# A change to a kernel

A Trainium2 kernel in raw Bass. Each change is traced through the code before it is run; then its result is given, and at the end why.

## The inputs

From the reference program:

~~~python
D_MODEL = 1024
BATCH = 1
SEQ = 256
DEPTH = 2
CHUNK = 64
N_A_LAYERS = max(1, DEPTH // 2)
N_B_LAYERS = DEPTH - N_A_LAYERS
N_HEADS = 16
HEAD_DIM = D_MODEL // N_HEADS
Q_BLOCK = 128
CONV_K = 31
N_EXPERTS = 16
N_GROUPS = 4
EXPERTS_PER_GROUP = N_EXPERTS // N_GROUPS
TOP_K = 2
D_EXPERT = D_MODEL
MOE_BLOCK = 256
ALPHA = (2.0 * DEPTH) ** 0.25
BETA = (8.0 * DEPTH) ** -0.25
LN_EPS = 1e-5
kernel_name = "yoco_conformer_fox_grouped_moe_deepnorm"
_drawn_inputs = setup_inputs
def setup_inputs(seed: int = 0) -> dict:
    key = jax.random.key(seed)
    ks = jax.random.split(key, 32)
    D, H, F, E = D_MODEL, N_HEADS, D_EXPERT, N_EXPERTS
    f32 = jnp.float32
    def nrm(i, shape, scale):
        return jax.random.normal(ks[i], shape, f32) * scale
    w_kvf = jnp.concatenate([
        nrm(20, (D, D), D ** -0.5),
        nrm(21, (D, D), BETA * D ** -0.5),
        nrm(22, (D, H), 0.1 * D ** -0.5)], axis=1)
    return {
        "x": nrm(0, (BATCH, SEQ, D), 1.0),
        "c": nrm(1, (BATCH, D), 1.0),
        "w_ada": nrm(2, (DEPTH, D, 6 * D), 0.1 * D ** -0.5),
        "b_ada": nrm(3, (DEPTH, 6 * D), 0.01),
        "ln_mix_g": 1.0 + nrm(4, (DEPTH, D), 0.02),
        "ln_mix_b": nrm(5, (DEPTH, D), 0.02),
        "ln_ffn_g": 1.0 + nrm(6, (DEPTH, D), 0.02),
        "ln_ffn_b": nrm(7, (DEPTH, D), 0.02),
        "w_pw1": nrm(8, (N_A_LAYERS, D, 2 * D), D ** -0.5),
        "b_pw1": nrm(9, (N_A_LAYERS, 2 * D), 0.01),
        "w_dw": nrm(10, (N_A_LAYERS, CONV_K, 1, D), CONV_K ** -0.5),
        "b_dw": nrm(11, (N_A_LAYERS, D), 0.01),
        "conv_ln_g": 1.0 + nrm(12, (N_A_LAYERS, D), 0.02),
        "conv_ln_b": nrm(13, (N_A_LAYERS, D), 0.02),
        "w_pw2": nrm(14, (N_A_LAYERS, D, D), BETA * D ** -0.5),
        "b_pw2": nrm(15, (N_A_LAYERS, D), 0.01),
        "w_ada_kv": nrm(16, (D, 2 * D), 0.1 * D ** -0.5),
        "b_ada_kv": nrm(17, (2 * D,), 0.01),
        "w_kvf": w_kvf,
        "b_f": 1.0 + 4.0 * jax.random.uniform(ks[23], (H,), f32),
        "w_q": nrm(24, (N_B_LAYERS, D, D), D ** -0.5),
        "w_o": nrm(25, (N_B_LAYERS, D, D), BETA * D ** -0.5),
        "router_w": nrm(26, (D, E), D ** -0.5),
        "router_b": nrm(27, (E,), 0.01),
        "w_gate": nrm(28, (DEPTH, E, D, F), D ** -0.5),
        "w_up": nrm(29, (DEPTH, E, D, F), D ** -0.5),
        "w_down": nrm(30, (DEPTH, E, F, D), BETA * F ** -0.5),
    }
def setup_inputs(seed=0):
    import zlib
    import numpy as np
    out = dict(_drawn_inputs(seed))
    spreads = {}
    factors = {'b_pw1': 3.617, 'conv_ln_g': 3.615, 'b_ada_kv': 4.046}
    for name, (base, spread) in spreads.items():
        noise = np.random.default_rng([zlib.crc32(name.encode()), seed]).standard_normal(out[name].shape)
        drawn = base * np.exp(spread * noise) if base else spread * noise
        out[name] = __import__('jax').numpy.asarray(drawn.astype(out[name].dtype))
    for name, factor in factors.items():
        out[name] = (out[name] * factor).astype(out[name].dtype)
    return out
~~~

## The kernel

This version passes the check below. Parts that the changes do not touch are left out, as marked.

~~~python
# ... lines 1 to 3 stand in the diff
from concourse import mybir
F32 = mybir.dt.float32
I32 = mybir.dt.int32
ALU = mybir.AluOpType
ACT = mybir.ActivationFunctionType
# ... lines 9 to 16 stand in the diff
def trunk_kernel(nc, x, c, w_ada, b_ada, ln_mix_g, ln_mix_b, ln_ffn_g, ln_ffn_b,
                 w_pw1, b_pw1, w_dw, b_dw, conv_ln_g, conv_ln_b, w_pw2, b_pw2,
                 w_ada_kv, b_ada_kv, w_kvf, b_f, w_q, w_o,
                 router_w, router_b, w_gate, w_up, w_down, out):
    DEPTH, E, D, F = w_gate.shape
    SEQ = x.shape[1]
# ... lines 23 to 26 left out
    TT = SEQ // P
    KD = D // P
    KH = KD // 2
    HALF = D // 2
# ... lines 31 to 38 stand in the diff
    SHIFTED = SEQ + 4 * (FOURS - 1)
    ADA_G = 4
# ... lines 41 to 47 left out
    L_MOE0 = L_ADA1_G0 + ADA_G
    L_ADA1_G1 = L_MOE0 + 6 * E
    L_WK = L_ADA1_G1 + ADA_G
    L_WV = L_WK + 2
    L_WQ = L_WV + 2
# ... lines 53 to 61 stand in the diff
        return w.rearrange("(h p k) f -> h p k f", h=2, p=P)
    wide_ada = [[w_ada[l, :, g * 2048:(g + 1) * 2048].rearrange("(p j k) f -> j p k f", j=ADA_G, k=2)
# ... lines 64 to 72 left out
    gate_h = w_gate.rearrange("l e (h p k) f -> (l e) h p k f", h=2, p=P)
    up_h = w_up.rearrange("l e (h p k) f -> (l e) h p k f", h=2, p=P)
    down_h = w_down.rearrange("l e (h p k) f -> (l e) h p k f", h=2, p=P)
    ctx = ExitStack()
    with ctx:
        def sb(name, shape, dt=F32):
# ... lines 79 to 89 stand in the diff
        colv = sb("colv", [P, KD, NROWS])
# ... lines 91 to 96 left out
        ident = sb("ident", [P, P])
        before = sb("before", [P, P])
        upto = sb("upto", [P, P])
# ... lines 100 to 106 stand in the diff
        eps = sb("eps", [P, 1])
# ... lines 108 to 118 left out
        r_w = sb("r_w", [P, TT, E])
# ... lines 120 to 126 stand in the diff
        def part(n, **kw):
# ... lines 128 to 141 stand in the diff
        colrows = part(D)
        brow = part(D)
        SG = part(2 * SEQ, to="p (b t) -> p b t", b=2)
        crstd = part(SEQ)
        taps4 = CV[:, KD - 1, :].rearrange("p (g k m) -> p g k m", g=4, k=KD)
        at[0] = 0
# ... lines 148 to 153 left out
        nfc = part(SEQ)
        hflat = hs[:, :, :].rearrange("p t d -> p (t d)")
        PR = hflat[:, 0:1152].rearrange("p (b n) -> p b n", b=3)
        PRT = hflat[:, 1152:1920].rearrange("p (b n) -> p b n", b=2)
        at[0] = 3 * KD * SEQ
# ... lines 159 to 166 stand in the diff
        c_in = sem("c_in")
# ... lines 168 to 189 left out
        spread_used = sem("spread_used")
        h_ready = sem("h_ready")
# ... lines 192 to 208 left out
        logits_done = sem("logits_done")
# ... lines 210 to 213 left out
        routed = sem("routed")
        G_built = sem("G_built")
        GW_built = sem("GW_built")
        X_summed = sem("X_summed")
# ... lines 218 to 224 stand in the diff
        hhT_copied = sem("hhT_copied")
        GW_turned = sem("GW_turned")
        GWT_copied = sem("GWT_copied")
        down_done = sem("down_done")
        yb_copied = sem("yb_copied")
# ... lines 230 to 271 left out
        SPREADS0 = 10
# ... lines 273 to 287 stand in the diff
            def load_pair(index, w):
# ... lines 289 to 301 stand in the diff
            load_wide(L_ADA0_G1, wide_ada[0][1])
# ... lines 303 to 315 left out
        def _(pool):
# ... lines 317 to 319 left out
            pool.memset(ident[:, :], 0.0).then_inc(consts, 1)
            pool.memset(before[:, :], 1.0).then_inc(consts, 1)
            pool.memset(upto[:, :], 1.0).then_inc(consts, 1)
            pool.memset(cmask[:, :], 0.0).then_inc(consts, 1)
            pool.memset(ones[:, :], 1.0).then_inc(consts, 1)
# ... lines 325 to 332 stand in the diff
            pool.wait_ge(consts, 10)
            pool.affine_select(out=ident[:, :], in_=ident[:, :], compare_op=ALU.not_equal, fill=1.0, base=0,
                               pattern=[[1, P]], channel_multiplier=-1).then_inc(consts, 1)
            pool.affine_select(out=before[:, :], in_=before[:, :], compare_op=ALU.is_gt, fill=0.0, base=0,
                               pattern=[[1, P]], channel_multiplier=-1).then_inc(consts, 1)
            pool.affine_select(out=upto[:, :], in_=upto[:, :], compare_op=ALU.is_ge, fill=0.0, base=0,
                               pattern=[[1, P]], channel_multiplier=-1).then_inc(consts, 1)
# ... lines 340 to 354 left out
            for h in range(2):
                pool.dma_start(wf[:, KH * h:KH * (h + 1), :],
                              w_kvf[HALF * h:HALF * (h + 1), 2 * D:2 * D + HEADS].rearrange("(p k) e -> p k e", p=P)).then_inc(router_in, 16)
# ... lines 358 to 360 left out
            for i, f in enumerate(CONV_PE):
                if i >= 2:
                    pool.wait_ge(shift_used, 4 * (i - 1))
                for q in range(4):
# ... lines 365 to 373 stand in the diff
                for q in range(4):
                    src = w.rearrange("(g q n) -> q g n", g=n, q=4)[q:q + 1]
                    act.dma_start(tile[32 * q:32 * q + 1, :, :], src).then_inc(signal, 16)
            for t in range(TT):
                act.dma_start(xs[:, t, :], x[0, t * P:(t + 1) * P, :]).then_inc(x_in, 16)
# ... lines 379 to 398 left out
            def layer_norm_root():
                act.wait_ge(y_ready, norms[0] // TT + 1)
                for t in range(TT):
                    act.activation(hs[:, t, :], PS[:, 2 * t:2 * t + 2, :].rearrange("p b n -> p (b n)"),
                                   ACT.Copy).then_inc(y_read, 1)
# ... lines 404 to 407 left out
            def moe(l):
# ... lines 409 to 442 stand in the diff
            for f in range(KD):
# ... lines 444 to 510 left out
            for t in range(TT):
                act.wait_ge(x_done, t + 1)
                act.dma_start(out[0, t * P:(t + 1) * P, :], xs[:, t, :]).then_inc(out_done, 16)
            act.wait_ge(out_done, 16 * TT)
# ... lines 515 to 527 stand in the diff
                    ins.then_inc(half_free, owed[0])
                    owed[0] = 0
            def ada_load(index, j, bank):
                arrived(index + j)
                for kk in range(2):
# ... lines 533 to 547 left out
            spreads = [0]
# ... lines 549 to 559 left out
            def spread_mod(tile, v):
                def row(i):
                    q = 2 * (v % 2) + i
                    return 32 * q, tile[32 * q:32 * q + 1, v // 2, :]
                spread_row(row)
# ... lines 565 to 573 stand in the diff
                for b in range(4):
# ... lines 575 to 581 stand in the diff
            def project(index, banks, done=None, chunk_ready=None):
                for h in range(2):
                    arrived(index + h)
                    for kk in range(KH):
# ... lines 586 to 600 left out
            def project_T(index, banks, done):
                for h in range(2):
                    arrived(index + h)
                    for kk in range(KH):
                        k = KH * h + kk
                        for f in range(KD):
                            last = pe.matmul(PS[:, banks + f // 2, (f % 2) * SEQ:(f % 2 + 1) * SEQ],
                                             quarter(index + h, kk, KH)[:, f * P:(f + 1) * P], hT[:, k, :],
                                             start=(k == 0 and f % 2 == 0), stop=(k == KD - 1),
                                             skip_group_check=True)
# ... lines 611 to 624 left out
            def moe(index, l):
# ... lines 626 to 649 left out
                if l == 0:
# ... lines 651 to 767 stand in the diff
                last.then_inc(y_ready, 1)
            n_pe = ctx.enter_context(pe.register("blocks_pe"))
            pe.reg_mov(n_pe, 0)
            pe.wait_ge(consts, CONSTS)
# ... lines 772 to 780 left out
            for q in range(4):
                for s in range(4):
                    of_shift = colv[:, :, s:TAPS:4]
                    last = pe.matmul(PS[32 * s:32 * s + 32, 1, 64 * q:64 * (q + 1)].rearrange("p (k m) -> p k m", k=KD)[:, :, 0:of_shift.shape[2]],
                                     ident[:, 32 * q:32 * q + 32], of_shift, start=True, stop=True,
                                     tile_position=(0, 32 * s), skip_group_check=True)
# ... lines 787 to 952 left out
        def _(dve):
            chain = [0]
            def link(ins):
                chain[0] += 1
                ins.then_inc(dchain, 1)
                dve.wait_ge(dchain, chain[0])
            turned, adas, spreads, norms, ys = [0], [0], [0], [0], [0]
# ... lines 960 to 970 left out
            def spread_banks():
                n = spreads[0]
                dve.wait_ge(spread, n + 1)
                spreads[0] += 1
                b = 4 + 2 * (n % 2)
                return PS[:, b:b + 2, :].rearrange("p b n -> p (b n)")
            def with_row(dst, src, op, done=None):
                row = spread_banks()
                for t in range(TT):
                    last = dve.tensor_tensor(dst[:, t, :], src[:, t, :], row, op)
                    if done is not None:
                        last.then_inc(done, 1)
                if done is not None:
                    return
# ... lines 985 to 994 stand in the diff
            hn = [0]
            def close_sublayer(ada_next=None, done=None):
                ys[0] += 1
                row = spread_banks()
# ... lines 999 to 1029 left out
            def moe(l):
# ... lines 1031 to 1056 left out
                link(dve.tensor_tensor(r_wn[:, :, 0:E], r_w[:, :, :], r_s[:, :].unsqueeze(2).to_broadcast([P, TT, E]), ALU.mult))
                dve.wait_ge(pos_done, l + 1)
                dve.wait_ge(sel_ready, l + 1)
                link(dve.scalar_tensor_tensor(out=r_pos[:, :, 0:E],
# ... lines 1061 to 1068 stand in the diff
                link(dve.tensor_scalar(blocks_i[:, :], r_n[:, :], 1.0, None, ALU.max))
# ... lines 1070 to 1123 stand in the diff
            dve.wait_ge(c_acted, 1)
            dve.tensor_copy(crep[:, :, :], cact[:, :].unsqueeze(2).to_broadcast([P, KD, 32])).then_inc(c_spread, 1)
# ... lines 1126 to 1139 left out
            for step, f, *taps in DVE_STEPS:
# ... lines 1141 to 1146 left out
                first, count = taps
                first = (first,) if isinstance(first, int) else first
                for i in range(count):
                    for fc, j0 in zip(f, first):
# ... lines 1151 to 1155 left out
                        else:
                            dve.wait_ge(dchain, tap_done[fc])
                            ins = dve.scalar_tensor_tensor(out=CV[:, fc, :], in0=U[:, fc, j:j + SEQ],
# ... lines 1159 to 1238 left out
def kernel(**inputs):
# ... lines 1240 to 1245 left out
    for name in _INS:
        a = _np.ascontiguousarray(inputs[name])
        arrays[f"in_{name}_dram"] = a
        args.append(nc.dram_tensor(f"in_{name}_dram", a.shape, _mybir.dt.from_np(a.dtype), kind="ExternalInput").ap())
    shape = arrays["in_x_dram"].shape
    args.append(nc.dram_tensor("out_0_dram", shape, _mybir.dt.float32, kind="ExternalOutput").ap())
# ... lines 1252 to 1254 left out
~~~

## The check

Each version is built for the chip and then run in the instruction-level simulator with its race detector on. The run must end, and the outputs must be finite and agree with the reference within bounds. A version can fail by a data race, a semaphore race, a deadlock, NaN or inf, wrong values, a read of memory that it has not written, or a refusal by the build. The simulator fills memory that was never written with NaN and refuses most reads of bytes that still belong to an earlier tile. The race detector takes semaphore waits and drains, with what follows from them, as order. Queue order serves between TensorE's matmuls and transposes, except in the row-tile case below; on another engine it does not order a compute instruction's write after an earlier compute instruction's read, whatever the distance. It also counts as data races, when nothing orders them, two engines on one PSUM bank and 32-partition quadrant, reads included; two matmuls from different row tiles of one tiling mode into one bank and quadrant; and two Pool instructions in which different Q7 cores both read or both write the same 16 partitions, the cores being counted from each operand's start partition. A wait on an engine's compute instruction covers its earlier compute instructions. Most reads of SBUF or PSUM bytes last written under another tensor's name are refused, padding included.

## Change 1, to the kernel above

~~~diff
--- before.py
+++ after.py
@@ -1,3 +1,4 @@
+import collections
 import math
 from contextlib import ExitStack
 import concourse.bass as bass
@@ -9,8 +10,8 @@
 AX = mybir.AxisListType
 P = 128
 BANK = 512
-SLOTS = 32
-STRIPS = 4
+SMALL = 32
+LARGE = 64
 RING = 8
 MASKED = -1e30
 LN_EPS = 1e-5
@@ -31,8 +32,7 @@
     PAD = TAPS - 1
     ALPHA = (2.0 * DEPTH) ** 0.25
     assert (D, F, TT, HD, E, DEPTH) == (1024, 1024, 2, 64, GROUPS * PER, 2)
-    QUART = D // STRIPS
-    assert HALF == BANK and SLOTS * STRIPS == P
+    assert HALF == BANK and LARGE == 2 * SMALL and 2 * LARGE == P
     ROW_BA, ROW_BB, ROW_BDW, ROW_LNG, ROW_LNB = range(TAPS, TAPS + 5)
     NROWS = TAPS + 5
     FOURS = (TAPS + 3) // 4
@@ -53,9 +53,27 @@
     L_ADA1_G2 = L_WQ + 2
     L_WO = L_ADA1_G2 + ADA_G
     L_MOE1 = L_WO + 2
-    UNROLL = 4
-    TURN = 6 * UNROLL
-    assert TURN % RING == 0 and E % UNROLL == 0
+    LOADS = L_MOE1 + 6 * E
+    EXTRA = 0
+    def layer_of(i):
+        return next((l for l, first in enumerate((L_MOE0, L_MOE1)) if first <= i < first + 6 * E), None)
+    home, earlier, visit, opens = [], [], [], {}
+    waiting, last_in, visits = collections.deque(range(RING)), {}, collections.Counter()
+    for i in range(LOADS):
+        l = layer_of(i)
+        if l is not None and i == (L_MOE0, L_MOE1)[l] + RING:
+            for s in range(RING, RING + EXTRA):
+                waiting.appendleft(s)
+                opens[i + s - RING] = l
+        if l is None:
+            waiting = collections.deque(s for s in waiting if s < RING)
+        s = waiting.popleft()
+        waiting.append(s)
+        home.append(s)
+        earlier.append(None if i in opens else last_in.get(s))
+        last_in[s] = i
+        visits[s] += 1
+        visit.append(visits[s])
     def halves(w):
         return w.rearrange("(h k p) f -> h p k f", h=2, p=P)
     def long_halves(w):
@@ -79,11 +97,13 @@
             return ctx.enter_context(nc.sbuf_tensor(name, shape, dt))
         def sem(name):
             return ctx.enter_context(nc.semaphore(name))
+        def slot(index):
+            return ring[:, home[index], :] if home[index] < RING else spare
         ring = sb("ring", [P, RING, KH * D])
         xs = sb("xs", [P, TT, D])
         hs = sb("hs", [P, TT, D])
-        hT = sb("hT", [P, KD, SEQ])
-        work = sb("work", [P, 7168])
+        work = sb("work", [P, 7168 + KD * SEQ])
+        hT = work[:, 7168:7168 + KD * SEQ].rearrange("p (k t) -> p k t", k=KD)
         modv = [sb(f"modv{l}", [P, 3, BANK]) for l in range(DEPTH)]
         modkv = sb("modkv", [P, 1, BANK])
         lnrows = sb("lnrows", [P, D])
@@ -100,7 +120,7 @@
         ones = sb("ones", [P, P])
         ones_d = sb("ones_d", [P, P])
         lane = sb("lane", [P, 32])
-        slot1 = sb("slot1", [P, SEQ + SLOTS])
+        slot1 = sb("slot1", [P, SMALL + SEQ + LARGE])
         cmask = sb("cmask", [P, P])
         plus1 = sb("plus1", [P, 3])
         later = sb("later", [P, 2 * GROUPS, PER])
@@ -120,7 +140,7 @@
         r_pos = sb("r_pos", [P, TT, E + 1])
         r_wn = sb("r_wn", [P, TT, E + 1])
         r_s = sb("r_s", [P, TT])
-        r_over = sb("r_over", [1, E, SEQ // SLOTS])
+        r_over = work[0:1, 4900:4900 + E * (SEQ // SMALL)].rearrange("o (e m) -> o e m", e=E)
         r_n = sb("r_n", [1, E])
         blocks_i = sb("blocks_i", [1, E], I32)
         at = [0]
@@ -128,14 +148,16 @@
             a = work[:, at[0]:at[0] + n]
             at[0] += n
             return a.rearrange(kw["to"], **{k: v for k, v in kw.items() if k != "to"}) if kw else a
-        Xg = part(QUART)
-        XT = part(QUART, to="p (c s) -> p c s", c=2)
+        Xg = part(BANK)
+        XT = part(KH * P, to="p (k c) -> p k c", k=KH)
         hh = part(BANK)
-        hhT = part(KH * 2 * SLOTS, to="p (c s) -> p c s", c=KH)
+        hhT = part(KH * P)
         yb = part(BANK)
-        G = part(TT * SLOTS, to="p (t s) -> p t s", t=TT)
-        GW = part(TT * P, to="p (t r s) -> p t r s", t=TT, r=STRIPS)
+        G = part(TT * LARGE, to="p (t s) -> p t s", t=TT)
+        GW = part(TT * P, to="p (t c) -> p t c", t=TT)
         GWT = part(SEQ)
+        assert at[0] <= 7168 + KD * SEQ - EXTRA * KH * D
+        spare = work[:, 7168 + KD * SEQ - KH * D:7168 + KD * SEQ]
         at[0] = 0
         U = part(KD * (SEQ + PAD + 1), to="p (k t) -> p k t", k=KD)
         CV = part(KD * SEQ, to="p (k t) -> p k t", k=KD)
@@ -159,8 +181,9 @@
         ltok, fq, rmax, nmax, rsum, rinv = (part(TT * HEADS, to="p (t h) -> p t h", t=TT) for _ in range(6))
         PS = ctx.enter_context(nc.psum_tensor("PS", [P, 8, BANK], F32))
         B_GATE, B_UP, B_Y, B_M = 4, 5, 6, 7
-        GU_BANK, X_BANK, GWT_BANK, HT_BANK, DOWN_BANK = 4, 5, 6, 7, 4
-        landed = [sem(f"landed{i}") for i in range(RING)]
+        GATE_BANK, UP_BANK, X_BANK, HT_BANK = 4, 5, 6, 7
+        GWT_BANK, DOWN_BANK = GATE_BANK, UP_BANK
+        landed = [sem(f"landed{i}") for i in range(RING + EXTRA)]
         half_free = sem("half_free")
         consts = sem("consts")
         colrows_in = sem("colrows_in")
@@ -218,7 +241,11 @@
         X_copied = sem("X_copied")
         X_turned = sem("X_turned")
         XT_copied = sem("XT_copied")
+        gate_done = sem("gate_done")
+        half_done = sem("half_done")
         gate_up_done = sem("gate_up_done")
+        half_down = sem("half_down")
+        tile_free = sem("tile_free")
         sil_ready = sem("sil_ready")
         hh_ready = sem("hh_ready")
         hh_turned = sem("hh_turned")
@@ -273,15 +300,18 @@
         block = ctx.enter_context(nc.Block())
         @block.sync
         def _(sp):
-            def load(index, source, turn=0):
-                if isinstance(turn, int):
-                    if index + 1 > RING:
-                        sp.wait_ge(half_free, index + 1 - RING)
-                else:
-                    sp.wait_ge(half_free, turn + (index + 1 - RING))
-                n = source.shape[-2]
-                sp.dma_start(ring[:, index % RING, :].rearrange("p (k f) -> p k f", k=n),
-                             source).then_inc(landed[index % RING], 16)
+            def load(index, source):
+                if index in opens:
+                    sp.wait_ge(logits_done, opens[index] + 1)
+                elif earlier[index] is not None:
+                    before_it = range(earlier[index] + 1)
+                    of_experts = sum(layer_of(i) is not None for i in before_it)
+                    if layer_of(earlier[index]) is None:
+                        sp.wait_ge(half_free, len(before_it) - of_experts)
+                    else:
+                        sp.wait_ge(tile_free, of_experts)
+                sp.dma_start(slot(index).rearrange("p (k f) -> p k f", k=source.shape[1]),
+                             source).then_inc(landed[home[index]], 16)
             def load_wide(index, w):
                 for j in range(ADA_G):
                     load(index + j, w[j])
@@ -289,13 +319,10 @@
                 for h in range(2):
                     load(index + h, w[h])
             def load_experts(index, l):
-                with sp.Fori(0, E // UNROLL) as turn:
-                    for i in range(UNROLL):
-                        e = turn * UNROLL + (l * E + i)
-                        for m, (w, h) in enumerate(((gate_h, 0), (up_h, 0), (gate_h, 1), (up_h, 1),
-                                                    (down_h, 0), (down_h, 1))):
-                            load(index + 6 * i + m,
-                                 w[bass.ds(e, 1), h].rearrange("o p k f -> (o p) k f"), turn * TURN)
+                for e in range(E):
+                    for m, (w, h) in enumerate(((gate_h, 0), (up_h, 0), (gate_h, 1), (up_h, 1),
+                                                (down_h, 0), (down_h, 1))):
+                        load(index + 6 * e + m, w[l * E + e, h])
             sp.dma_start(cact[:, :], c.rearrange("o (p k) -> (o p) k", p=P)).then_inc(c_in, 16)
             load_wide(L_ADA0_G0, wide_ada[0][0])
             load_wide(L_PW1, wide_pw1)
@@ -325,8 +352,8 @@
             pool.memset(ones_d[:, :], 1.0 / D).then_inc(consts, 1)
             pool.memset(plus1[:, :], 1.0).then_inc(consts, 1)
             pool.memset(eps[:, :], LN_EPS).then_inc(consts, 1)
-            slot1i = hflat[:, 0:SEQ + SLOTS].bitcast(I32)
-            pool.iota(slot1i, [[1, SEQ + SLOTS]], base=1 - SLOTS, channel_multiplier=0).then_inc(consts, 1)
+            slot1i = hflat[:, 0:SMALL + SEQ + LARGE].bitcast(I32)
+            pool.iota(slot1i, [[1, SMALL + SEQ + LARGE]], base=1 - SMALL, channel_multiplier=0).then_inc(consts, 1)
             for v in range(PER):
                 last = pool.memset(later[:, :, v:v + 1], float(PER - 1 - v))
             last.then_inc(consts, 1)
@@ -365,9 +392,21 @@
                     last = pool.tensor_tensor(stacks(i)[:, q], lane[:, :].unsqueeze(1).to_broadcast([P, FOURS, 32]),
                                               taps4[:, q, f, :].unsqueeze(2).to_broadcast([P, FOURS, 32]), ALU.mult)
                 last.then_inc(stack_ready, 1)
+            passes = ctx.enter_context(pool.register("passes_pool"))
+            pool.reg_mov(passes, 0)
+            def free_tiles(l):
+                pool.wait_ge(routed, l + 1)
+                with pool.Fori(0, E) as e:
+                    blocks = pool.value_load(blocks_i[0:1, bass.ds(e, 1)], min_val=1, max_val=SEQ // SMALL)
+                    pool.reg_add(passes, passes, (blocks + 1) // 2)
+                    for signal, tiles in ((half_done, 2), (gate_up_done, 2), (half_down, 1), (down_done, 1)):
+                        pool.wait_ge(signal, passes)
+                        pool.sem_inc(tile_free, tiles)
+            free_tiles(0)
             pool.wait_ge(spread_used, SPREADS0)
             for r, w in enumerate((ln_mix_g, ln_mix_b, ln_ffn_g, ln_ffn_b)):
                 pool.dma_start(lnrows[32 * r:32 * r + 1, :], w[1:2, :]).then_inc(rows_in[1], 16)
+            free_tiles(1)
         @block.scalar
         def _(act):
             def load_bias(tile, w, n, signal):
@@ -409,34 +448,37 @@
                 act.wait_ge(lmax_ready, l + 1)
                 act.activation(r_ex[:, :, :], r_ex[:, :, :], ACT.Exp).then_inc(lexp_ready, 1)
                 def take_x(n):
-                    act.wait_ge(X_summed, n)
-                    act.activation(Xg, PS[:, X_BANK, 0:QUART], ACT.Copy).then_inc(X_copied, 1)
-                def gate(n):
-                    act.wait_ge(gate_up_done, n)
-                    act.activation(hh[64:P, :], PS[0:64, GU_BANK, :], ACT.Silu).then_inc(sil_ready, 1)
-                def take_result(n):
+                    act.wait_ge(X_summed, n + l)
+                    act.activation(Xg, PS[:, X_BANK, :], ACT.Copy).then_inc(X_copied, 1)
+                def large():
+                    n = act.snap(n_act) + 1
+                    act.wait_ge(gate_done, n)
+                    act.activation(hh, PS[:, GATE_BANK, :], ACT.Silu).then_inc(sil_ready, 1)
+                    take_x(n + 1)
                     act.wait_ge(hh_turned, n)
-                    act.activation(hhT.rearrange("p c s -> p (c s)"), PS[:, HT_BANK, 0:KH * 2 * SLOTS],
-                                   ACT.Copy).then_inc(hhT_copied, 1)
+                    act.activation(hhT, PS[:, HT_BANK, :], ACT.Copy).then_inc(hhT_copied, 1)
                     act.wait_ge(down_done, n)
                     act.activation(yb, PS[:, DOWN_BANK, :], ACT.Copy).then_inc(yb_copied, 1)
+                    act.reg_add(n_act, n_act, 1)
+                def small():
+                    n = act.snap(n_act) + 1
+                    act.wait_ge(gate_up_done, n)
+                    act.activation(hh[64:P, :], PS[0:64, GATE_BANK, :], ACT.Silu).then_inc(sil_ready, 1)
+                    take_x(n + 1)
+                    act.wait_ge(hh_turned, n)
+                    act.activation(hhT[:, 0:KH * LARGE], PS[:, HT_BANK, 0:KH * LARGE], ACT.Copy).then_inc(hhT_copied, 1)
+                    act.wait_ge(down_done, n)
+                    act.activation(yb, PS[:, DOWN_BANK, :], ACT.Copy).then_inc(yb_copied, 1)
+                    act.reg_add(n_act, n_act, 1)
                 act.wait_ge(routed, l + 1)
                 take_x(act.snap(n_act) + 1)
                 with act.Fori(0, E) as e:
-                    blocks = act.value_load(blocks_i[0:1, bass.ds(e, 1)], min_val=1, max_val=SEQ // SLOTS)
+                    blocks = act.value_load(blocks_i[0:1, bass.ds(e, 1)], min_val=1, max_val=SEQ // SMALL)
                     with act.If(blocks > 1):
-                        with act.Fori(0, blocks - 1):
-                            n = act.snap(n_act) + 1
-                            gate(n)
-                            take_x(n + 1)
-                            take_result(n)
-                            act.reg_add(n_act, n_act, 1)
-                    n = act.snap(n_act) + 1
-                    gate(n)
-                    with act.If(e < E - 1):
-                        take_x(n + 1)
-                    take_result(n)
-                    act.reg_add(n_act, n_act, 1)
+                        with act.Fori(0, blocks // 2):
+                            large()
+                    with act.If(blocks % 2 > 0):
+                        small()
             n_act = ctx.enter_context(act.register("blocks_act"))
             act.reg_mov(n_act, 0)
             copy_hT()
@@ -515,13 +557,9 @@
         @block.tensor
         def _(pe):
             def quarter(index, k, n):
-                return ring[:, index % RING, :].rearrange("p (k f) -> p k f", k=n)[:, k, :]
-            def arrived(index, turn=None):
-                rounds = index // RING
-                if turn is None:
-                    pe.wait_ge(landed[index % RING], 16 * (rounds + 1))
-                else:
-                    pe.wait_ge(landed[index % RING], turn * (16 * TURN // RING) + 16 * (rounds + 1))
+                return slot(index).rearrange("p (k f) -> p k f", k=n)[:, k, :]
+            def arrived(index):
+                pe.wait_ge(landed[home[index]], 16 * visit[index])
             owed = [0]
             def behind(ins):
                 if owed[0]:
@@ -565,9 +603,6 @@
             def spread_ln(r):
                 spread_row(lambda i: (32 * r, lnrows[32 * r:32 * r + 1, i * BANK:(i + 1) * BANK]))
             hs_turned = [0]
-            hs_by_chunk = hs[:, :, :].rearrange("s t (h p k) -> s t h k p", h=2, k=KH)
-            def hs_chunk(t, h, k):
-                return hs_by_chunk[:, t, h, k, :]
             def turn_h():
                 n = hs_turned[0]
                 pe.wait_ge(h_ready, 2 * n + 2)
@@ -575,7 +610,7 @@
                     for k in (2 * b, 2 * b + 1):
                         for t in range(TT):
                             last = pe.transpose(PS[:, b, (k % 2) * SEQ + t * P:(k % 2) * SEQ + (t + 1) * P],
-                                                hs_chunk(t, k // KH, k % KH), ident[:, :])
+                                                hs[:, t, k * P:(k + 1) * P], ident[:, :])
                     last.then_inc(h_turned, 1)
                 hs_turned[0] += 1
                 pe.wait_ge(hT_copied, 4 * (n + 1))
@@ -651,117 +686,125 @@
                     zero_sums()
                     pe.wait_ge(ada_added, 5)
                 def sum_x(n):
-                    pe.wait_ge(G_built, n)
+                    pe.wait_ge(G_built, n + l)
                     for t in range(TT):
-                        for q in range(STRIPS):
-                            chunks = hs_by_chunk[:, t, q // 2, 2 * (q % 2):2 * (q % 2) + 2, :]
-                            last = pe.matmul(PS[SLOTS * q:SLOTS * (q + 1), X_BANK, 0:QUART], G[:, t, :],
-                                             chunks, start=(t == 0),
-                                             stop=(t == TT - 1), tile_position=(0, SLOTS * q),
-                                             skip_group_check=True)
+                        for h in range(2):
+                            last = pe.matmul(PS[LARGE * h:LARGE * (h + 1), X_BANK, :], G[:, t, :],
+                                             hs[:, t, h * HALF:(h + 1) * HALF], start=(t == 0), stop=(t == TT - 1),
+                                             tile_position=(0, LARGE * h), skip_group_check=True)
                     last.then_inc(X_summed, 1)
                 def turn_x(n):
-                    pe.wait_ge(X_copied, n)
-                    for cc in range(2):
-                        last = pe.transpose(PS[:, X_BANK, QUART + cc * P:QUART + (cc + 1) * P],
-                                            Xg[:, cc * P:(cc + 1) * P], ident[:, :])
+                    pe.wait_ge(X_copied, n + l)
+                    for kk in range(KH):
+                        last = pe.transpose(PS[:, X_BANK, kk * P:(kk + 1) * P], Xg[:, kk * P:(kk + 1) * P], ident[:, :])
                     last.then_inc(X_turned, 1)
-                def gate_up(n, load, turn, frees):
-                    pe.wait_ge(XT_copied, n)
-                    for h in range(2):
-                        arrived(load + 2 * h, turn)
-                        arrived(load + 2 * h + 1, turn)
-                        for kk in range(KH):
-                            q, cc = 2 * h + kk // 2, kk % 2
-                            for strip in range(STRIPS):
-                                half = strip % 2
-                                last = pe.matmul(PS[SLOTS * strip:SLOTS * (strip + 1), GU_BANK, :],
-                                                 XT[:, cc, SLOTS * q:SLOTS * (q + 1)],
-                                                 quarter(load + 2 * h + strip // 2, kk, KH)[:, half * BANK:(half + 1) * BANK],
-                                                 start=(h == 0 and kk == 0), stop=(h == 1 and kk == KH - 1),
-                                                 tile_position=(0, SLOTS * strip), skip_group_check=True)
-                        if h == 0 and frees:
-                            last.then_inc(half_free, 2)
-                    last.then_inc(gate_up_done, 1)
-                def turn_gw_await_hh(n, frees):
+                def turn_gw(n):
                     pe.wait_ge(GW_built, n)
                     for t in range(TT):
-                        if t == TT - 1:
-                            pe.wait_ge(hh_ready, n)
-                        last = pe.transpose(PS[:, GWT_BANK, t * P:(t + 1) * P],
-                                            GW[:, t, :, :].rearrange("p r s -> p (r s)"), ident[:, :])
-                        if frees and t == 0:
-                            last.then_inc(half_free, 2)
+                        last = pe.transpose(PS[:, GWT_BANK, t * P:(t + 1) * P], GW[:, t, :], ident[:, :])
                     last.then_inc(GW_turned, 1)
-                def turn_hh(n):
+                def combine(n):
+                    pe.wait_ge(yb_copied, n + l + 1)
+                    pe.wait_ge(GWT_copied, n + l + 1)
+                    for t in range(TT):
+                        for h in range(2):
+                            pe.matmul(PS[:, 2 * t + h, :], GWT[LARGE * h:LARGE * (h + 1), t * P:(t + 1) * P],
+                                      yb[LARGE * h:LARGE * (h + 1), :], start=False, stop=False,
+                                      skip_group_check=True)
+                def columns(tile, k, half):
+                    return quarter(tile, k, KH)[:, half * BANK:(half + 1) * BANK]
+                def large(load):
+                    n = pe.snap(n_pe) + 1
+                    def product(tile, h, bank, signal):
+                        arrived(tile)
+                        for kk in range(KH):
+                            for half in range(2):
+                                last = pe.matmul(PS[LARGE * half:LARGE * (half + 1), bank, :],
+                                                 XT[:, kk, LARGE * h:LARGE * (h + 1)], columns(tile, kk, half),
+                                                 start=(h == 0 and kk == 0), stop=(h == 1 and kk == KH - 1),
+                                                 tile_position=(0, LARGE * half), skip_group_check=True)
+                        if signal is not None:
+                            last.then_inc(signal, 1)
+                    pe.wait_ge(XT_copied, n + l)
+                    product(load, 0, GATE_BANK, None)
+                    combine(n - 1)
+                    product(load + 1, 0, UP_BANK, half_done)
+                    product(load + 2, 1, GATE_BANK, gate_done)
+                    product(load + 3, 1, UP_BANK, gate_up_done)
+                    sum_x(n + 1)
+                    pe.wait_ge(hh_ready, n)
                     for cc in range(KH):
-                        last = pe.transpose(PS[:, HT_BANK, cc * 2 * SLOTS:(cc + 1) * 2 * SLOTS],
+                        last = pe.transpose(PS[:, HT_BANK, cc * P:(cc + 1) * P],
+                                            hh.rearrange("s (p k) -> s k p", k=KH)[:, cc, :], ident[:, :])
+                    last.then_inc(hh_turned, 1)
+                    turn_gw(n)
+                    turn_x(n + 1)
+                    pe.wait_ge(hhT_copied, n)
+                    for h in range(2):
+                        arrived(load + 4 + h)
+                        for kk in range(KH):
+                            for half in range(2):
+                                last = pe.matmul(PS[LARGE * half:LARGE * (half + 1), DOWN_BANK, :],
+                                                 hhT[:, kk * P + LARGE * h:kk * P + LARGE * (h + 1)],
+                                                 columns(load + 4 + h, kk, half),
+                                                 start=(h == 0 and kk == 0), stop=(h == 1 and kk == KH - 1),
+                                                 tile_position=(0, LARGE * half), skip_group_check=True)
+                        last.then_inc((half_down, down_done)[h], 1)
+                    pe.wait_ge(GWT_copied, n + l + 1)
+                    pe.reg_add(n_pe, n_pe, 1)
+                def small(load):
+                    n = pe.snap(n_pe) + 1
+                    pe.wait_ge(XT_copied, n + l)
+                    for h in range(2):
+                        arrived(load + 2 * h)
+                        arrived(load + 2 * h + 1)
+                        for kk in range(KH):
+                            for strip in range(4):
+                                last = pe.matmul(PS[SMALL * strip:SMALL * (strip + 1), GATE_BANK, :],
+                                                 XT[:, kk, LARGE * h:LARGE * h + SMALL],
+                                                 columns(load + 2 * h + strip // 2, kk, strip % 2),
+                                                 start=(h == 0 and kk == 0), stop=(h == 1 and kk == KH - 1),
+                                                 tile_position=(0, SMALL * strip), skip_group_check=True)
+                                if h == 1 and kk == strip == 0:
+                                    last.then_inc(gate_done, 1)
+                        last.then_inc((half_done, gate_up_done)[h], 1)
+                        if h == 0:
+                            combine(n - 1)
+                    sum_x(n + 1)
+                    pe.wait_ge(hh_ready, n)
+                    turn_gw(n)
+                    for cc in range(KH):
+                        last = pe.transpose(PS[:, HT_BANK, cc * LARGE:(cc + 1) * LARGE],
                                             hh[64:P, :].rearrange("s (p k) -> s k p", k=KH)[:, cc, :], ident[64:P, 64:P])
                     last.then_inc(hh_turned, 1)
-                def down(n, load, turn, frees):
+                    turn_x(n + 1)
                     pe.wait_ge(hhT_copied, n)
                     for h in range(2):
-                        arrived(load + 4 + h, turn)
+                        arrived(load + 4 + h)
                         for kk in range(KH):
                             for half in range(2):
                                 strip = 2 * half + kk % 2
-                                last = pe.matmul(PS[SLOTS * strip:SLOTS * (strip + 1), DOWN_BANK, :],
-                                                 hhT[:, kk, SLOTS * h:SLOTS * (h + 1)],
-                                                 quarter(load + 4 + h, kk, KH)[:, half * BANK:(half + 1) * BANK],
+                                last = pe.matmul(PS[SMALL * strip:SMALL * (strip + 1), DOWN_BANK, :],
+                                                 hhT[:, kk * LARGE + SMALL * h:kk * LARGE + SMALL * (h + 1)],
+                                                 columns(load + 4 + h, kk, half),
                                                  start=(h == 0 and kk < 2), stop=(h == 1 and kk >= KH - 2),
-                                                 tile_position=(0, SLOTS * strip), skip_group_check=True)
-                        if h == 0 and frees:
-                            last.then_inc(half_free, 1)
-                    last.then_inc(down_done, 1)
-                def combine(n, frees):
-                    pe.wait_ge(yb_copied, n)
-                    pe.wait_ge(GWT_copied, n)
-                    for t in range(TT):
-                        for q in range(2):
-                            last = pe.matmul(PS[:, 2 * t + q, :],
-                                             GWT[64 * q:64 * (q + 1), t * P:(t + 1) * P],
-                                             yb[64 * q:64 * (q + 1), :], start=False, stop=False,
-                                             skip_group_check=True)
-                            if frees and t == q == 0:
-                                last.then_inc(half_free, 1)
-                def expert(load, turn, blocks, closes_turn):
-                    with pe.If(blocks > 1):
-                        with pe.Fori(0, blocks - 1):
-                            n = pe.snap(n_pe) + 1
-                            gate_up(n, load, turn, False)
-                            sum_x(n + 1)
-                            turn_gw_await_hh(n, False)
-                            turn_hh(n)
-                            turn_x(n + 1)
-                            down(n, load, turn, False)
-                            combine(n, False)
-                            pe.reg_add(n_pe, n_pe, 1)
-                    n = pe.snap(n_pe) + 1
-                    gate_up(n, load, turn, True)
-                    if closes_turn:
-                        with pe.If(turn < E // UNROLL - 1):
-                            sum_x(n + 1)
-                    else:
-                        sum_x(n + 1)
-                    turn_gw_await_hh(n, True)
-                    turn_hh(n)
-                    if closes_turn:
-                        with pe.If(turn < E // UNROLL - 1):
-                            turn_x(n + 1)
-                    else:
-                        turn_x(n + 1)
-                    down(n, load, turn, True)
-                    combine(n, True)
+                                                 tile_position=(0, SMALL * strip), skip_group_check=True)
+                        last.then_inc((half_down, down_done)[h], 1)
+                    pe.wait_ge(GWT_copied, n + l + 1)
                     pe.reg_add(n_pe, n_pe, 1)
                 pe.wait_ge(routed, l + 1)
                 first = pe.snap(n_pe) + 1
                 sum_x(first)
                 turn_x(first)
-                with nc.Fori(0, E // UNROLL, engines=bass.OrderedEngineSet([pe.engine]), hint_back_edge=True) as turn:
-                    for i in range(UNROLL):
-                        blocks = pe.value_load(blocks_i[0:1, bass.ds(turn * UNROLL + i, 1)], min_val=1,
-                                               max_val=SEQ // SLOTS)
-                        expert(index + 6 * i, turn, blocks, i == UNROLL - 1)
+                for e in range(E):
+                    blocks = pe.value_load(blocks_i[0:1, e:e + 1], min_val=1, max_val=SEQ // SMALL)
+                    with pe.If(blocks > 1):
+                        with pe.Fori(0, blocks // 2):
+                            large(index + 6 * e)
+                    with pe.If(blocks % 2 > 0):
+                        small(index + 6 * e)
+                combine(pe.snap(n_pe))
+                pe.wait_ge(XT_copied, pe.snap(n_pe) + (l + 1))
                 for b in range(4):
                     last = pe.matmul(PS[:, b, 0:1], ident[0:1, 1:2].to_broadcast([1, P]), hs[0:1, 0, 0:1],
                                      start=False, stop=True, skip_group_check=True)
@@ -985,10 +1028,18 @@
                 last.then_inc(spread_used, 1)
                 dve.wait_ge(spread_used, spreads[0])
             def modulate():
-                with_row(hs, xs, ALU.mult)
+                def by_chunk(a):
+                    return a.rearrange("s (h p k) -> s h k p", h=2, k=KH)
+                def chunks(t):
+                    return hs[:, t, :].rearrange("s (h k p) -> s h k p", h=2, k=KH)
                 row = spread_banks()
                 for t in range(TT):
-                    dve.tensor_tensor(hs[:, t, :], hs[:, t, :], row, ALU.add).then_inc(h_ready, 1)
+                    last = dve.tensor_tensor(chunks(t), by_chunk(xs[:, t, :]), by_chunk(row), ALU.mult)
+                last.then_inc(spread_used, 1)
+                dve.wait_ge(spread_used, spreads[0])
+                row = spread_banks()
+                for t in range(TT):
+                    dve.tensor_tensor(chunks(t), chunks(t), by_chunk(row), ALU.add).then_inc(h_ready, 1)
                 hn[0] += 2
                 dve.wait_ge(h_ready, hn[0])
                 dve.sem_inc(spread_used, 1)
@@ -1061,8 +1112,8 @@
                                               in0=PS[:, B_UP, 0:TT * E].rearrange("p (t e) -> p t e", t=TT),
                                               scalar=1.0, in1=r_sel[:, :, :], op0=ALU.add, op1=ALU.mult))
                 cnt = PS[0:1, B_M, 0:E]
-                NB = SEQ // SLOTS
-                limits = slot1[0:1, SLOTS - 1:SLOTS - 1 + SEQ].rearrange("o (m s) -> o m s", s=SLOTS)[:, :, 0]
+                NB = SEQ // SMALL
+                limits = slot1[0:1, SMALL - 1:SMALL - 1 + SEQ].rearrange("o (m s) -> o m s", s=SMALL)[:, :, 0]
                 link(dve.tensor_tensor(r_over[:, :, :], cnt.unsqueeze(2).to_broadcast([1, E, NB]),
                                        limits.unsqueeze(1).to_broadcast([1, E, NB]), ALU.is_gt))
                 link(dve.tensor_reduce(r_n[:, :], r_over[:, :, :], AX.X, ALU.add))
@@ -1070,54 +1121,65 @@
                 dve.sem_inc(routed, 1)
                 if l == 0:
                     add_ada(modv[1], 0, B_Y)
-                def slots_of(end_slot):
-                    return slot1[:, bass.ds(end_slot, SLOTS)]
-                def build_G(e, end_slot):
+                def slots_of(start, n):
+                    return slot1[:, bass.ds(start + SMALL, n)]
+                def build_G(e, start):
                     for t in range(TT):
-                        last = dve.tensor_scalar(G[:, t, :], slots_of(end_slot), r_pos[:, t, bass.ds(e, 1)], None,
+                        last = dve.tensor_scalar(G[:, t, :], slots_of(start, LARGE), r_pos[:, t, bass.ds(e, 1)], None,
                                                  ALU.is_equal)
                     last.then_inc(G_built, 1)
-                def build_GW(e, end_slot):
-                    slots = slots_of(end_slot).unsqueeze(1).to_broadcast([P, STRIPS, SLOTS])
+                def build_GW(e, start, n):
+                    slots = slots_of(start, n).unsqueeze(1).to_broadcast([P, P // n, n])
                     for t in range(TT):
-                        last = dve.tensor_scalar(GW[:, t, :, :], slots, r_pos[:, t, bass.ds(e, 1)],
-                                                 r_wn[:, t, bass.ds(e, 1)], ALU.is_equal, ALU.mult)
+                        last = dve.tensor_scalar(GW[:, t, :].rearrange("p (r s) -> p r s", s=n), slots,
+                                                 r_pos[:, t, bass.ds(e, 1)], r_wn[:, t, bass.ds(e, 1)],
+                                                 ALU.is_equal, ALU.mult)
                     last.then_inc(GW_built, 1)
                 def take_xT(n):
-                    dve.wait_ge(X_turned, n)
-                    dve.tensor_copy(XT.rearrange("p c s -> p (c s)"), PS[:, X_BANK, QUART:2 * QUART]).then_inc(XT_copied, 1)
-                def times_up(n):
-                    dve.wait_ge(sil_ready, n)
-                    dve.tensor_tensor(hh[64:P, :], hh[64:P, :], PS[64:P, GU_BANK, :], ALU.mult).then_inc(hh_ready, 1)
+                    dve.wait_ge(X_turned, n + l)
+                    dve.tensor_copy(XT.rearrange("p k c -> p (k c)"), PS[:, X_BANK, :]).then_inc(XT_copied, 1)
                 def take_weights(n):
                     dve.wait_ge(GW_turned, n)
                     dve.tensor_copy(GWT, PS[:, GWT_BANK, 0:SEQ]).then_inc(GWT_copied, 1)
+                def large(e, start, next_e, next_start):
+                    n = dve.snap(n_dve) + 1
+                    build_GW(e, start, LARGE)
+                    build_G(next_e, next_start)
+                    dve.wait_ge(gate_up_done, n)
+                    dve.wait_ge(sil_ready, n)
+                    dve.tensor_tensor(hh, hh, PS[:, UP_BANK, :], ALU.mult).then_inc(hh_ready, 1)
+                    take_weights(n)
+                    take_xT(n + 1)
+                    dve.reg_add(n_dve, n_dve, 1)
+                def small(e, start):
+                    n = dve.snap(n_dve) + 1
+                    build_GW(e, start, SMALL)
+                    build_G(e + 1, 0)
+                    dve.wait_ge(sil_ready, n)
+                    dve.tensor_tensor(hh[64:P, :], hh[64:P, :], PS[64:P, GATE_BANK, :], ALU.mult).then_inc(hh_ready, 1)
+                    take_weights(n)
+                    take_xT(n + 1)
+                    dve.reg_add(n_dve, n_dve, 1)
+                dve.memset(yb, 0.0).then_inc(yb_copied, 1)
+                dve.memset(GWT, 0.0).then_inc(GWT_copied, 1)
+                link(dve.memset(r_pos[:, :, E:E + 1], 0.0))
                 dve.wait_ge(routed, l + 1)
-                build_G(0, SLOTS)
-                build_GW(0, SLOTS)
+                build_G(0, 0)
                 take_xT(dve.snap(n_dve) + 1)
                 with dve.Fori(0, E) as e:
-                    blocks = dve.value_load(blocks_i[0:1, bass.ds(e, 1)], min_val=1, max_val=SEQ // SLOTS)
+                    blocks = dve.value_load(blocks_i[0:1, bass.ds(e, 1)], min_val=1, max_val=SEQ // SMALL)
                     with dve.If(blocks > 1):
-                        with dve.Fori(0, blocks - 1) as j:
-                            n = dve.snap(n_dve) + 1
-                            build_G(e, (j + 2) * SLOTS)
-                            times_up(n)
-                            take_weights(n)
-                            take_xT(n + 1)
-                            build_GW(e, (j + 2) * SLOTS)
-                            dve.reg_add(n_dve, n_dve, 1)
-                    n = dve.snap(n_dve) + 1
-                    with dve.If(e < E - 1):
-                        build_G(e + 1, SLOTS)
-                    times_up(n)
-                    take_weights(n)
-                    with dve.If(e < E - 1):
-                        take_xT(n + 1)
-                        build_GW(e + 1, SLOTS)
-                    dve.reg_add(n_dve, n_dve, 1)
+                        with dve.Fori(0, blocks // 2) as j:
+                            dve.reg_add(more, blocks - 2 * j, -2)
+                            dve.reg_mov(more, blocks - 2 * j - 2)
+                            dve.reg_alu(more, more, 1, ALU.min)
+                            more_in = dve.snap(more, min_val=0, max_val=1)
+                            large(e, j * LARGE, e + 1 - more_in, (j + 1) * LARGE * more_in)
+                    with dve.If(blocks % 2 > 0):
+                        small(e, (blocks // 2) * LARGE)
             n_dve = ctx.enter_context(dve.register("blocks_dve"))
             dve.reg_mov(n_dve, 0)
+            more = ctx.enter_context(dve.register("more_dve"))
             dve.memset(U[:, :, 0:PAD], 0.0)
             link(dve.memset(U[:, :, PAD + SEQ:PAD + SEQ + 1], 0.0))
             dve.wait_ge(consts, CONSTS)
~~~

### Trace

1. Hunks in order.
 - Header: SLOTS/STRIPS become SMALL=32, LARGE=64.
 - Tables `home`, `earlier`, `visit`, `opens`, with EXTRA=0.
 - `slot()`; `hT` becomes a view of `work` (7168+2048 columns); `slot1` widens to 352; `r_over` moves to `work[0:1, 4900:5028]`.
 - MoE parts resized; banks GATE=GWT=4, UP=DOWN=5, X=6, HT=7.
 - New semaphores `gate_done`, `half_done`, `half_down`, `tile_free`.
 - SP loads wait on `tile_free` for expert tiles; expert loops are unrolled.
 - Pool gains `free_tiles`.
 - ACT, PE and DVE get `large` and `small` passes, with `combine` deferred by one pass.
 - `modulate` writes `hs` in chunk order and `turn_h` reads it contiguously.

2. Ring tables. `popleft` then `append` over 8 slots gives home = i % 8, visit = i//8 + 1, earlier = i-8. EXTRA=0 leaves `opens` empty and `spare` unused. Load 8 waits `half_free` >= 1, as before. The first loads of L_ADA1_G1 have earlier = tile 88 of the 96 expert tiles, so the wait is `tile_free` >= 89; Pool steps 88, 90, and 90 covers tile 88. Later non-expert loads wait on `half_free` counted without the experts, and the PE no longer adds expert frees there. The counts agree.

3. Does Pool free a tile before its last read? `reg_add(passes, passes, (blocks + 1) // 2)` equals blocks//2 + blocks%2, the passes of that expert. `half_done` sits on the last matmul of tile load+1 (large) or of both h=0 tiles (small); `gate_up_done` covers load+2 and load+3; `half_down` and `down_done` cover one tile each. 2+2+1+1 = 6. Reads precede the increment on the PE, Pool waits, then increments, then SP waits: closed. Pool's last `value_load` of layer 0 precedes the increments that admit the tiles that layer 1 needs, so DVE's layer 1 write of `blocks_i` is ordered too.

4. Pool's `lnrows` DMA now follows `free_tiles(0)`. Those rows are layer 1's (`w[1:2, :]`), and `free_tiles(0)` needs only PE passes of layer 0. No cycle appears.

5. Space. `work` grows by the 8192 B per partition that `hT` gave up; `slot1` gains 256 B and `r_over` gives back 512 B. MoE parts: 5*512 + 128 + 256 + 256 = 3200, below 4900 and below `hT` at 7168. `r_over` lies inside `colrows` (4344 to 5368), whose use belongs to the start of the kernel, and inside attention's first 6144 columns. DVE writes it after the router's count, which follows the mix sublayer through y, norm and h. All are one tensor name, so no foreign-name read arises.

6. `modulate`. The output view is (h k p), the input view (h p k): three free dims per operand, with one PSUM input, and `s3s3d3_tt` takes three 3-D patterns. hs[512h+128k+p] = value at 512h+4p+k, so `hs[:, t, k*P:(k+1)*P]` is what `hs_chunk` gave. The multiply is followed by a wait on `spread_used` before the in-place add, which closes the same-engine read after write. The number of spreads is unchanged.

7. Layout in a large pass. X rows are 64h+slot; XT[:, kk, 64h:64h+64] holds D index 512h+4p+kk, and `gate_h` is "(h p k)": match. hh rows are 64*half+slot; the transposed columns of chunk cc give F index 512*half+4p+cc, against `down_h` with h: match. GW repeats 64 slots twice, and yb rows 64h go to bank 2t+h. In a small pass, yb strips 2*half+kk%2 hold partial sums, and GW repeats 32 slots four times, adding both. Match.

8. Slot bounds. slot1[k] = k-31, so start 0 reads index 32, value 1. At blocks=8, j=3, more_in=0 and the next start is 0. At blocks=7, j=2, the next start is 192. The largest static bound, 256+32+64 = 352, is exactly the width. The limits start at index 31, value 0. Column E of `r_pos` is memset and linked before use, so the dummy G is zero against slots 1 to 64.

9. Counts. Each layer adds N passes plus one extra G, X and XT. In layer 1, `sum_x(N+1)` waits `G_built` >= N+2, and layer 0 left N+1. `X_copied`, `X_turned` and `XT_copied` follow alike. `combine(0)` waits `yb_copied` >= 1, the memset. Could ACT's increment meet that? ACT's first yb copy waits `down_done` 1, which follows `combine(0)`; in layer 1 the memset follows all of layer 0's. Closed.

10. Order inside a large pass. DVE builds GW and the next G before waiting. PE: products, `sum_x(n+1)`, wait `hh_ready`. ACT: `gate_done`, silu, `take_x(n+1)`. DVE: `sil_ready`, multiply. PE: hh transposes, `turn_gw`, `turn_x`; ACT copies hhT; PE runs down. Every wait has an earlier source. The small pass behaves the same with `gate_up_done`; its `gate_done` keeps the count for a later large pass.

11. Banks. Bank 4: GWT transposes follow `hh_ready`, hence ACT's silu; the next gate follows `pe.wait_ge(GWT_copied, n + l + 1)`. Bank 5: down follows `hh_ready`; the next up product follows `combine(n - 1)`, which waits yb. In a small pass bank 5 is written first by down, again after combine. Bank 6: `sum_x(n+1)` follows `XT_copied` n, `turn_x` follows `X_copied`. Bank 7: the next hh transpose follows the wait on hhT. In a small pass ACT reads partitions 0-63 and DVE 64-127 of bank 4, in different quadrants and in sequence. Combine's row tiles h=0 and h=1 use different banks 2t+h.

12. SBUF reuse. G is rewritten after `X_turned` n, past `sum_x(n)`. GW follows `GW_turned` n-1. GWT(n) follows `GW_turned` n, queued after `combine(n-1)`. yb(n) follows `down_done` n, also after it. hh follows `hh_turned`, and hhT follows `down_done`. The initial memsets of yb and GWT come after the count that DVE read, when conv or attention data there is spent.

13. Unprinted behaviour: whether many snaps on the PE, the product `(j + 1) * LARGE * more_in` and expressions inside `reg_add` suit the builder. The Trainium skill does not say; no verdict rests there.

14. Weighing. No step left a fault. The riskiest access is yb/GWT read one pass late in `combine(n - 1)` beside shared banks 4 and 5; `pe.wait_ge(yb_copied, n + l + 1)` and the closing wait on `GWT_copied` cover it. The forecast is a pass, with builder limits as the remaining doubt.

Verdict before the run: it passes the check (chance of passing: 76 in 100).

### Result

The version passed the check.

## Why change 1 passed

A near version failed with a data race:

~~~text
PsumBankConflict: PSUM bank conflict (core 0): PE WRITE(PS) and the earlier DVE READ(PS) both use PSUM bank 6, partitions 0-31, and nothing orders them: the earlier instruction is DVE instruction #385 and engine PE is only synchronized with DVE instructions through #384.
Prior Instruction I-9700 : DVE TensorCopy wait:S[X_turned]>=R[DVE_tmp_9697] out=[dt.float32@work_set+512:[[9216, 128], [1, 512]]] in=[dt.float32@PS_set+3072:[[4096, 128], [1, 512]]]  update:S[XT_copied]++1
[cut]
~~~

From that version to this one:

~~~diff
--- before.py
+++ after.py
@@ -56,8 +56,10 @@
     LOADS = L_MOE1 + 6 * E
     EXTRA = 0
+    def layer_of(i):
+        return next((l for l, first in enumerate((L_MOE0, L_MOE1)) if first <= i < first + 6 * E), None)
     home, earlier, visit, opens = [], [], [], {}
     waiting, last_in, visits = collections.deque(range(RING)), {}, collections.Counter()
     for i in range(LOADS):
-        l = next((l for l, first in enumerate((L_MOE0, L_MOE1)) if first <= i < first + 6 * E), None)
+        l = layer_of(i)
         if l is not None and i == (L_MOE0, L_MOE1)[l] + RING:
             for s in range(RING, RING + EXTRA):
@@ -244,4 +246,5 @@
         gate_up_done = sem("gate_up_done")
         half_down = sem("half_down")
+        tile_free = sem("tile_free")
         sil_ready = sem("sil_ready")
         hh_ready = sem("hh_ready")
@@ -302,5 +305,10 @@
                     sp.wait_ge(logits_done, opens[index] + 1)
                 elif earlier[index] is not None:
-                    sp.wait_ge(half_free, earlier[index] + 1)
+                    before_it = range(earlier[index] + 1)
+                    of_experts = sum(layer_of(i) is not None for i in before_it)
+                    if layer_of(earlier[index]) is None:
+                        sp.wait_ge(half_free, len(before_it) - of_experts)
+                    else:
+                        sp.wait_ge(tile_free, of_experts)
                 sp.dma_start(slot(index).rearrange("p (k f) -> p k f", k=source.shape[1]),
                              source).then_inc(landed[home[index]], 16)
@@ -394,5 +402,5 @@
                     for signal, tiles in ((half_done, 2), (gate_up_done, 2), (half_down, 1), (down_done, 1)):
                         pool.wait_ge(signal, passes)
-                        pool.sem_inc(half_free, tiles)
+                        pool.sem_inc(tile_free, tiles)
             free_tiles(0)
             pool.wait_ge(spread_used, SPREADS0)
@@ -797,4 +805,5 @@
                         small(index + 6 * e)
                 combine(pe.snap(n_pe))
+                pe.wait_ge(XT_copied, pe.snap(n_pe) + (l + 1))
                 for b in range(4):
                     last = pe.matmul(PS[:, b, 0:1], ident[0:1, 1:2].to_broadcast([1, P]), hs[0:1, 0, 0:1],
~~~

The weak place is the end of an expert loop. The old kernel skipped the look-ahead after the last expert: `with pe.If(turn < E // UNROLL - 1)` on the PE and `with dve.If(e < E - 1)` on DVE. Now every pass runs `sum_x(n + 1)`, `turn_x(n + 1)` and `take_xT(n + 1)`, so the last pass leaves one DVE read of bank 6 that no later pass of that layer waits for. `pe.wait_ge(XT_copied, pe.snap(n_pe) + (l + 1))` closes it: with N passes so far, DVE has made N copies plus one opening copy per layer, N + l + 1.

The near version lacks this wait. Its message names a DVE TensorCopy of PS+3072 (bank 6 of 512-word banks) into work+512, which is `XT`, updating `XT_copied`. The PE was synchronized only through DVE #384, likely the `GWT` copy that the pass's closing `GWT_copied` wait covers; `take_xT` follows it as #385. The PE instruction is cut off; it is likely a later spread or projection into bank 6.

The deciding rule, stated in the check and the PSUM page, is that two engines on one bank and quadrant need order, reads included. The change from `half_free` to `tile_free` separates Pool's increments from the PE's; no run shows what that alone prevents.

On a chip. No chip run of this version is shown, and a pass in the simulator leaves that open.

The trace in hindsight. The forecast was right, but the deciding line was never examined. Step 11 treats bank 6 only within passes ("`sum_x(n+1)` follows `XT_copied` n, `turn_x` follows `X_copied`"). Step 9 counts the extra copy per layer but does not ask what orders it before the PE's next use of bank 6.

Step 2 is false in "Pool steps 88, 90": 14 experts give 84, then 86, 88, 89 and 90, so `half_down` itself reaches 89; its conclusion stands.

Step 14 misjudges the risk in "The riskiest access is yb/GWT": the near version's run failed at the trailing `XT` copy.

Step 5's lifetimes and step 12's "conv or attention data there is spent" rest partly on left-out lines. The pass settles step 13's builder doubts.

To carry over. When a change makes a software-pipelined loop look ahead on its last pass too, check what orders the final extra PSUM read, on another engine, before TensorE's next write to that bank and quadrant after the loop.
